# A change to a kernel

A Trainium2 kernel in raw Bass. Each change is traced through the code before it is run; then its result is given, and at the end why.

## The inputs

From the reference program:

~~~python
D_MODEL = 1024
BATCH = 1
SEQ = 256
DEPTH = 2
CHUNK = 64
Q_BLOCK = 128
CONV_WIDTH = 1024
CONV_GROUPS = 16
CONV_K = 3
MLA_HEADS = 16
QK_NOPE = 64
QK_ROPE = 32
V_DIM = 64
Q_LORA = 256
KV_LORA = 128
ROPE_THETA = 10000.0
N_BRANCH = 2
D_FF_DENSE = 2816
N_EXPERTS = 8
TOP_K = 2
D_FF_EXPERT = 1792
N_DENSE = (DEPTH + 1) // 2
N_MOE = DEPTH // 2
EPS = 1e-6
IN_SIZES = (CONV_WIDTH, CONV_WIDTH, CONV_WIDTH, Q_LORA, KV_LORA + QK_ROPE, N_BRANCH * D_MODEL)
IN_COLS = sum(IN_SIZES)
kernel_name = "hybrid_shortconv_mla_moe_trunk"
_drawn_inputs = setup_inputs
def setup_inputs(seed: int = 0) -> dict:
    key = jax.random.key(seed)
    ks = jax.random.split(key, 32)
    def nrm(k, shape, fan_in):
        return jax.random.normal(k, shape, jnp.float32) * (fan_in ** -0.5)
    def gain(k, shape):
        return 1.0 + 0.05 * jax.random.normal(k, shape, jnp.float32)
    x = jax.random.normal(ks[0], (BATCH, SEQ, D_MODEL), jnp.float32)
    offset = jax.random.randint(ks[1], (BATCH,), 0, 64, dtype=jnp.int32) * CHUNK
    positions = offset[:, None] + jnp.arange(SEQ, dtype=jnp.int32)[None, :]
    H = MLA_HEADS
    return {
        "x": x,
        "positions": positions,
        "norm_mix": gain(ks[2], (DEPTH, D_MODEL)),
        "w_in": nrm(ks[3], (DEPTH, D_MODEL, IN_COLS), D_MODEL),
        "b_gate": 0.02 * jax.random.normal(ks[4], (DEPTH, N_BRANCH * D_MODEL), jnp.float32),
        "conv_w": nrm(ks[5], (DEPTH, CONV_K, 1, CONV_WIDTH), CONV_K),
        "w_conv_out": nrm(ks[6], (DEPTH, CONV_WIDTH, D_MODEL), CONV_WIDTH),
        "norm_q": gain(ks[7], (DEPTH, Q_LORA)),
        "norm_kv": gain(ks[8], (DEPTH, KV_LORA)),
        "w_uq": nrm(ks[9], (DEPTH, Q_LORA, H * (QK_NOPE + QK_ROPE)), Q_LORA),
        "w_ukv": nrm(ks[10], (DEPTH, KV_LORA, H * (QK_NOPE + V_DIM)), KV_LORA),
        "w_attn_out": nrm(ks[11], (DEPTH, H * V_DIM, D_MODEL), H * V_DIM),
        "w_mix_out": nrm(ks[12], (DEPTH, D_MODEL, D_MODEL), D_MODEL),
        "norm_ffn": gain(ks[13], (DEPTH, D_MODEL)),
        "dense_w_gate": nrm(ks[14], (N_DENSE, D_MODEL, D_FF_DENSE), D_MODEL),
        "dense_w_up": nrm(ks[15], (N_DENSE, D_MODEL, D_FF_DENSE), D_MODEL),
        "dense_w_down": nrm(ks[16], (N_DENSE, D_FF_DENSE, D_MODEL), D_FF_DENSE),
        "router_w": nrm(ks[17], (N_MOE, D_MODEL, N_EXPERTS), D_MODEL),
        "moe_w_gate": nrm(ks[18], (N_MOE, N_EXPERTS, D_MODEL, D_FF_EXPERT), D_MODEL),
        "moe_w_up": nrm(ks[19], (N_MOE, N_EXPERTS, D_MODEL, D_FF_EXPERT), D_MODEL),
        "moe_w_down": nrm(ks[20], (N_MOE, N_EXPERTS, D_FF_EXPERT, D_MODEL), D_FF_EXPERT),
        "norm_final": gain(ks[21], (D_MODEL,)),
    }
def setup_inputs(seed=0):
    import zlib
    import numpy as np
    out = dict(_drawn_inputs(seed))
    spreads = {}
    factors = {'norm_q': 2.828, 'norm_kv': 3.466}
    for name, (base, spread) in spreads.items():
        noise = np.random.default_rng([zlib.crc32(name.encode()), seed]).standard_normal(out[name].shape)
        drawn = base * np.exp(spread * noise) if base else spread * noise
        out[name] = __import__('jax').numpy.asarray(drawn.astype(out[name].dtype))
    for name, factor in factors.items():
        out[name] = (out[name] * factor).astype(out[name].dtype)
    return out
~~~

## The kernel

This version passes the check below. Parts that the changes do not touch are left out, as marked.

~~~python
from contextlib import ExitStack
import concourse.bass as bass
import numpy as np
from concourse import mybir
F32 = mybir.dt.float32
F32R = mybir.dt.float32r
I32 = mybir.dt.int32
U32 = mybir.dt.uint32
ACT = mybir.ActivationFunctionType
ALU = mybir.AluOpType
AX = mybir.AxisListType.X
ds = bass.ds
P = 128
D = 1024
KC = D // P
S = 256
NT = S // P
DEPTH = 2
CHUNK = 64
CONV_K = 3
# ... lines 21 to 25 left out
LC = (Q_LORA + KV_LORA) // P
F_DENSE, F_EXPERT, EXPERTS = 2816, 1792, 8
# ... lines 28 to 40 left out
MIX = (0, MIXER + DENSE)
FFN = (MIXER, 2 * MIXER + DENSE)
# ... lines 43 to 61 left out
HN, HK = HALF // 2, HALF // P
GU_N = 2 * KC
STEPS = 2 * EXPERTS
ROUNDS = 2
RAW_SLOTS, W_SLOTS, SLOT_W = 12, 6, 1024
GRANULES = [(r, k, n) for r in range(ROUNDS) for k in range(STEPS + 1) for n in range(GU_N + HK)
# ... lines 68 to 91 left out
def build_trunk(nc, x, positions, norm_mix, w_in, b_gate, conv_w, w_conv_out, norm_q, norm_kv, w_uq, w_ukv,
# ... lines 93 to 95 left out
    with ctx:
        sizeof = 4
        at = [(nc.sbuf_base + 31) // 32 * 32]
        def place(name, shape, dt=F32):
            t = nc.alloc_sbuf_tensor_at(name, shape, dt, offset=at[0])
            at[0] += (int(np.prod(shape[1:])) * sizeof + 31) // 32 * 32
            return t
        def regions(*groups):
            start, end, got = at[0], at[0], []
            for group in groups:
                at[0] = start
                got += [place(*t) for t in group]
                end = max(end, at[0])
            at[0] = end
            return got
        def sem(name):
            return ctx.enter_context(nc.semaphore(name))
        raw = place("raw", [P, 2, 3, SLOT])
        w_hi = place("w_hi", [P, 3, SLOT], F32R)
        w_lo = place("w_lo", [P, 3, SLOT], F32R)
        h = place("h", [P, NT, D])
        aT_hi = place("aT_hi", [P, KC, S], F32R)
        aT_lo = place("aT_lo", [P, KC, S], F32R)
        ident = place("ident", [P, P])
        mask = place("mask", [P, 3 * P])
        cos = place("cos", [P, NT, RH])
        sin = place("sin", [P, NT, RH])
        COL_LAT_GAIN, COL_NORM = DEPTH * CONV_K * KC, DEPTH * (CONV_K * KC + LC)
# ... lines 124 to 131 stand in the diff
        small = place("small", [P, 64])
        sq_sum, var = small[:, 0:2], small[:, 2:4]
        rstd = [small[:, 42 + 2 * N:44 + 2 * N] for N in range(2 * DEPTH + 1)]
# ... lines 135 to 140 left out
        mixed, y_hi, y_lo = regions(
            [("mixed", [P, NT, D])],
            [("y_hi", [P, D], F32R), ("y_lo", [P, D], F32R)])
        gates, xn_hi, xn_lo = regions(
            [("gates", [P, NT, 2 * D])],
            [("xn_hi", [P, NT, D], F32R), ("xn_lo", [P, NT, D], F32R)])
# ... lines 147 to 153 stand in the diff
             ("hT_hi_buf", [P, HALF], F32R), ("hT_lo_buf", [P, HALF], F32R),
             ("rt", [P, NT, 11, EXPERTS]),
# ... lines 156 to 163 stand in the diff
        hT_hi, hT_lo = (b[:, 0:HC * S].rearrange("p (c s) -> p c s", s=S) for b in (hT_hi_buf, hT_lo_buf))
# ... lines 165 to 170 stand in the diff
        x_hiT, x_loT = (aT_hi, bT_hi), (aT_lo, bT_lo)
        rope_t = mixed[:, 0, :].rearrange("p (n h d) -> p n h d", n=4, h=HEADS)
        assert at[0] <= nc.sbuf_usable_end, at[0] - nc.sbuf_usable_end
        bank = [ctx.enter_context(nc.psum_tensor(f"bank{i}", [P, NB], F32)) for i in range(8)]
        B_QK, B_S, B_PT, B_O = 4, 5, 6, 7
        B_T = 4
        B_LAT, B_LT = 4, 6
        raw_in = [sem(f"raw_in{j}") for j in range(3)]
        hi_made = [sem(f"hi_made{j}") for j in range(3)]
        lo_made = [sem(f"lo_made{j}") for j in range(3)]
        used = [sem(f"used{j}") for j in range(3)]
        h_in = [sem(f"h_in{t}") for t in range(NT)]
        rows_in, gain_in, bias_in, router_in, pos_in = (sem(n) for n in (
            "rows_in", "gain_in", "bias_in", "router_in", "pos_in"))
        ident_made, consts_made, cols_tr, cols_made = (sem(n) for n in ("ident_made", "consts_made", "cols_tr", "cols_made"))
        sq_act, sq_dve, rstd_made, xs_made = (sem(n) for n in ("sq_act", "sq_dve", "rstd_made", "xs_made"))
        tr_made, tr_hi, tr_lo = (sem(n) for n in ("tr_made", "tr_hi", "tr_lo"))
        out_made, act_out, dve_out = sem("out_made"), [sem("act_out0"), sem("act_out1")], [sem("dve_out0"), sem("dve_out1")]
        lat_squared, lat_rstd_made, lat_scaled, lat_tr, lat_hi, lat_lo = (sem(n) for n in (
            "lat_squared", "lat_rstd_made", "lat_scaled", "lat_tr", "lat_hi", "lat_lo"))
        z_made, z_tr, z_in, b_tr, prod_made, prod_hi, prod_lo = (sem(n) for n in (
            "z_made", "z_tr", "z_in", "b_tr", "prod_made", "prod_hi", "prod_lo"))
        heads_ready, kv_act, qk_tr, qk_in, s_made, max_made, p_made, p_tr, p_in, o_made, o_in = (sem(n) for n in (
            "heads_ready", "kv_act", "qk_tr", "qk_in", "s_made", "max_made", "p_made", "p_tr", "p_in", "o_made", "o_in"))
        inv_made, gate_made, m_made = (sem(n) for n in ("inv_made", "gate_made", "m_made"))
        gu_made, silu_made, hid_made, hid_tr, hT_hi_made, hT_lo_made, h_new = (sem(n) for n in (
            "gu_made", "silu_made", "hid_made", "hid_tr", "hT_hi_made", "hT_lo_made", "h_new"))
        xn_hi_made, xn_lo_made, chosen_made, ranks_made, iota_made, flag_made, sel_made, x_hi_tr, x_lo_tr, x_hi_in, x_lo_in, selT_tr, selT_in, y_hi_made, y_lo_made, back_made = (
            sem(n) for n in ("xn_hi_made", "xn_lo_made", "chosen_made", "ranks_made", "iota_made", "flag_made", "sel_made", "x_hi_tr", "x_lo_tr",
                             "x_hi_in", "x_lo_in", "selT_tr", "selT_in", "y_hi_made", "y_lo_made", "back_made"))
# ... lines 201 to 208 stand in the diff
        B_XHI, B_XLO = (4, 5, 6, 7), (2, 3, 0, 1)
        B_BACK = (4, 5, 6, 7)
        OUTS = 1 + PAIRS
# ... lines 212 to 216 left out
        def wait_residual(eng, N):
            if N == 0:
                for t in range(NT):
                    eng.wait_ge(h_in[t], 16)
            elif N % 2:
                for t in range(NT):
                    wait_read(eng, N // 2, PAIRS - 1, t)
            else:
                eng.wait_ge(h_new, (4, 4 + 4 * EXPERTS)[N // 2 - 1])
# ... lines 226 to 231 left out
        def norm_gain_col(N, c):
            at_col = COL_NORM + (N % 2 * DEPTH + N // 2) * KC + c
            return cols[:, at_col:at_col + 1]
# ... lines 235 to 242 left out
                eng.wait_ge(used[j], MIX[L] + b + 1)
        def wait_pair_free(eng, L, pair, t):
            if pair >= 2:
# ... lines 246 to 251 stand in the diff
            kind, n, q = what
            if kind == "hidden":
                eng.wait_ge(e_hT_lo_made, 2 * (STEPS * r + n) + q + 1)
# ... lines 255 to 258 left out
            elif kind == "sel":
# ... lines 260 to 262 left out
        def second_round(eng, round_of, after=None):
# ... lines 264 to 271 left out
        def _(sp):
            loaded_reg = sp.alloc_register("loaded")
            def load(b, j, first, parts, settled=False):
# ... lines 275 to 280 left out
                if settled or b >= 2:
                    sp.wait_ge(lo_made[j], b - 1)
# ... lines 283 to 308 left out
            for L in range(DEPTH):
# ... lines 310 to 331 left out
                else:
                    def expert_loads(r):
                        for i in range(PER_ROUND * r, PER_ROUND * (r + 1)):
                            _, k, n = GRANULES[i]
                            if RAW_BEFORE[i] is None:
                                s = (i + RAW_SLOTS // 2) % RAW_SLOTS
                                sp.wait_ge(lo_made[s % 6 // 2], MIX[1] + (BLK_MIX, BLK_MIX + 1)[s < RAW_SLOTS // 2] + 1)
                            else:
                                sp.wait_ge(e_lo_made, RAW_BEFORE[i] + 1)
                            if n < GU_N:
                                w, c, col = (moe_w_gate, moe_w_up)[n // KC][0], n % KC, k % 2 * HALF
                                src = w[k // 2, c * P:(c + 1) * P, col:col + HALF]
                            else:
                                row = ((k - 1) % 2 * HK + n - GU_N) * P
                                src = moe_w_down[0][(k - 1) // 2, row:row + P, :]
                            sp.dma_start(raw_of(i), src).then_inc(e_raw_in[i % RAW_SLOTS], 16)
# ... lines 348 to 354 stand in the diff
        def _(pool):
            links = [0]
            def link(ins):
                links[0] += 1
                ins.then_inc(pool_link, 1)
                pool.wait_ge(pool_link, links[0])
            for t in range(NT):
                pool.dma_start(pos_i[:, t:t + 1], positions[0, t * P:(t + 1) * P].rearrange("(p o) -> p o", o=1)).then_inc(pos_in, 16)
            link(pool.memset(ident[:, :], 0.0))
            pool.affine_select(out=ident[:, :], in_=ident[:, :], compare_op=ALU.not_equal, fill=1.0, base=0,
                               pattern=[[-1, P]], channel_multiplier=1).then_inc(ident_made, 1)
# ... lines 366 to 369 left out
            pool.memset(lat_scale[:, 0:2], 1.0 / Q_LORA)
            pool.memset(lat_scale[:, 2:4], 1.0 / KV_LORA)
            inv_freq = np.float32(THETA) ** (-np.arange(0, ROPE, 2, dtype=np.float32) / np.float32(ROPE))
# ... lines 373 to 394 stand in the diff
                link(pool.tensor_tensor(lat_rstd, lat_var, minus_half, ALU.pow))
                pool.wait_ge(rstd_made, 2 * L + 1)
                for n in range(2):
                    pool.tensor_tensor(lat_rstd[:, 2 * n:2 * n + 2], lat_rstd[:, 2 * n:2 * n + 2], rstd[2 * L],
# ... lines 399 to 415 stand in the diff
                act.wait_ge(raw_in[j], raw_value(b, j, first))
                if settled or b >= 1:
                    act.wait_ge(used[j], b)
                act.activation(w_hi[:, j, 0:n], raw[:, b % 2, j, 0:n], ACT.Copy).then_inc(hi_made[j], 1)
            def his(L, b):
                first = MIX[L] if b < MIXER else FFN[L]
                for j in range(3 if b < MIXER else 2):
                    hi(MIX[L] + b, j, mixer_sizes(b)[j], first)
            def square_tile(N):
                wait_residual(act, N)
                act.activation(xs[:, 0, :], h[:, 0, :], ACT.Square, accum_out=sq_sum[:, 0:1]).then_inc(sq_act, 1)
            def transposed_hi(use, dst, banks=range(4)):
                for n in banks:
                    act.wait_ge(tr_made, 4 * use + n + 1)
                    act.activation(dst[:, 2 * n:2 * n + 2, :], bank[B_T + n][:, :].rearrange("p (c s) -> p c s", s=S),
                                   ACT.Copy).then_inc(tr_hi, 1)
            def residual_hi(N, use, halves):
                for n in (n for u in halves for n in (2 * u, 2 * u + 1)):
                    act.wait_ge(tr_made, 4 * use + n + 1)
                    for x in range(2):
                        last = act.activation(aT_hi[:, 2 * n + x, :], bank[B_T + n][:, x * S:(x + 1) * S], ACT.Copy,
                                              scale=norm_gain_col(N, 2 * n + x))
                    last.then_inc(tr_hi, 1)
            def out_copy(L, pair, dst):
                for t in range(NT):
                    wait_out(act, L, pair, t)
                    act.activation(dst(t), bank[2 * (pair % 2) + t][:, :], ACT.Copy,
                                   scale=rstd[2 * L][:, t:t + 1] if pair < PAIR_UQ else 1.0).then_inc(act_out[t], 1)
            def mixer(L):
# ... lines 445 to 466 left out
                for t in range(NT):
                    act.activation(mixed[:, t, LAT - ROPE:LAT], bank[B_LAT + t][:, LAT - ROPE:LAT], ACT.Copy,
                                   scale=rstd[2 * L][:, t:t + 1]).then_inc(lat_scaled, 1)
                act.wait_ge(lat_rstd_made, 2 * (L + 1))
                for t in range(NT):
                    for n, (a, b) in enumerate(((0, Q_LORA), (Q_LORA, Q_LORA + KV_LORA))):
                        act.activation(mixed[:, t, a:b], bank[B_LAT + t][:, a:b], ACT.Copy,
                                       scale=lat_rstd[:, 2 * n + t:2 * n + t + 1]).then_inc(lat_scaled, 1)
                for p in range(6):
# ... lines 476 to 481 left out
                    if p == 1:
                        for c in range(LC):
                            act.wait_ge(lat_tr, 2 * L + (1 if c < 2 else 2))
                            act.activation(lT_hi[:, c, :], bank[B_LT + c // 2][:, c % 2 * S:(c % 2 + 1) * S], ACT.Copy,
                                           scale=latent_gain_col(L, c)).then_inc(lat_hi, 1)
# ... lines 487 to 517 left out
                for n in range(HEADS + 3):
# ... lines 519 to 532 left out
                    if 2 <= n <= HEADS + 1:
# ... lines 534 to 536 left out
                        act.activation(pT[:, :], bank[B_PT][:, 0:3 * P], ACT.Copy).then_inc(p_in, 1)
# ... lines 538 to 553 left out
                if L == 0:
                    hi(B + MIXER, 0, SLOT, FFN[0])
                    residual_hi(1, 3, (0,))
                    hi(B + MIXER, 1, SLOT, FFN[0])
                    residual_hi(1, 3, (1,))
# ... lines 559 to 575 stand in the diff
                    act.activation(sg[:, t, :], bank[B_GU + t][:, 0:HB], ACT.Silu,
                                   scale=rstd[1][:, t:t + 1]).then_inc(silu_made, 1)
            def hidden_hi(fb):
                act.wait_ge(hid_tr, fb + 1)
                act.activation(hT_hi[:, :, :], bank[B_HT][:, :].rearrange("p (c s) -> p c s", s=S), ACT.Copy).then_inc(hT_hi_made, 1)
            def ffn_step(F, fb, first, ahead):
                hi(F - 1, 2, SLOT, first, True)
                hidden_hi(fb - 1)
                if ahead:
                    hi(F + 1, 0, SLOT, first, True)
                    silu(F, fb)
                    hi(F + 1, 1, SLOT, first, True)
            act.dma_start(rowc[0:COL_LAT_GAIN, :], conv_w.rearrange("l k o (c p) -> (l k o c) p", p=P)).then_inc(rows_in, 16)
            r = COL_LAT_GAIN
            for part in (norm_q, norm_kv, norm_mix, norm_ffn):
                n = DEPTH * part.shape[1] // P
# ... lines 592 to 599 stand in the diff
            act.wait_ge(rstd_made, 2)
            silu(F, 0)
            hi(F + 1, 1, SLOT, F, True)
# ... lines 603 to 605 left out
            hi(F + DENSE - 1, 2, SLOT, F, True)
            silu(F + DENSE - 1, DENSE - 1)
            hi(MIX[1], 0, LAT_SIZES[0], MIX[1])
# ... lines 609 to 620 stand in the diff
                               ACT.Copy).then_inc(x_hi_in, 1)
            def pair_lo(r, p, q, b):
                act.wait_ge(x_lo_tr, 4 * (EXPERTS // 2 * r + p) + q + 1)
                act.activation(x_loT[p % 2][:, 2 * q:2 * q + 2, :], bank[b][:, :].rearrange("p (c s) -> p c s", s=S),
                               ACT.Copy).then_inc(x_lo_in, 1)
            def sel_transposed(r, p, b):
                act.wait_ge(selT_tr, EXPERTS // 2 * r + p + 1)
                act.activation(selT[:, p % 2, :, :], bank[b][:, :].rearrange("p (x s) -> p x s", s=S), ACT.Copy).then_inc(selT_in, 1)
            def expert_silu(r, k):
                act.wait_ge(e_used, SEQ[r, k, KC - 1] + 1)
                if r or k:
                    act.wait_ge(e_hid_made, 2 * (STEPS * r + k))
                for u in range(2):
                    act.activation(sg_buf[:, u * HN:(u + 1) * HN], bank[B_GATE[u]][:, 0:HN], ACT.Silu).then_inc(e_silu_made, 1)
            def hidden_hi_half(r, k, q, b):
                act.wait_ge(e_hid_tr, 2 * (STEPS * r + k) + q + 1)
                c0, c1 = ((0, 4), (4, HK))[q]
                act.activation(hT_hi_buf[:, c0 * P:c1 * P], bank[b][:, 0:(c1 - c0) * P], ACT.Copy).then_inc(e_hT_hi_made, 1)
            def output_hi(r, e):
                act.wait_ge(e_used, SEQ[r, 2 * e + 2, GU_N + HK - 1] + 1)
                for u in range(2):
                    act.activation(y_hi[:, u * NB:(u + 1) * NB], bank[B_Y[u]][:, :], ACT.Copy).then_inc(y_hi_made, 1)
# ... lines 643 to 674 left out
        def _(dve):
            links = [0]
            def link(*ins):
                for i in ins:
                    links[0] += 1
                    i.then_inc(dve_link, 1)
                dve.wait_ge(dve_link, links[0])
            def lo(b, j, n):
                dve.wait_ge(hi_made[j], b + 1)
                dve.tensor_tensor(w_lo[:, j, 0:n], raw[:, b % 2, j, 0:n], w_hi[:, j, 0:n].bitcast(F32),
                                  ALU.subtract).then_inc(lo_made[j], 1)
# ... lines 686 to 688 left out
            def square_tile(N):
                wait_residual(dve, N)
                dve.tensor_tensor_reduce(out=xs[:, 1, :], in0=h[:, 1, :], in1=h[:, 1, :], scale=1.0, scalar=0.0,
# ... lines 692 to 698 stand in the diff
            def transposed_lo(use, dst, dst_hi, banks=range(4)):
                for n in banks:
                    dve.wait_ge(tr_hi, 4 * use + n + 1)
                    dve.tensor_tensor(dst[:, 2 * n:2 * n + 2, :], bank[B_T + n][:, :].rearrange("p (c s) -> p c s", s=S),
                                      dst_hi[:, 2 * n:2 * n + 2, :].bitcast(F32), ALU.subtract).then_inc(tr_lo, 1)
            def residual_lo(N, use, halves):
                for n in (n for u in halves for n in (2 * u, 2 * u + 1)):
                    dve.wait_ge(tr_hi, 4 * use + n + 1)
                    for x in range(2):
                        last = dve.scalar_tensor_tensor(out=aT_lo[:, 2 * n + x, :], in0=bank[B_T + n][:, x * S:(x + 1) * S],
                                                        scalar=norm_gain_col(N, 2 * n + x),
                                                        in1=aT_hi[:, 2 * n + x, :].bitcast(F32), op0=ALU.mult, op1=ALU.subtract)
                    last.then_inc(tr_lo, 1)
            def heads_of(t, d):
                return t.rearrange("p (h d) -> p h d", d=d)
            def rotary_table():
# ... lines 715 to 729 left out
                dve.tensor_scalar(ang[:, 1], ang[:, 0], 0.5, None, ALU.mult).then_inc(angle_made, 1)
# ... lines 731 to 741 left out
            def mixer(L):
# ... lines 743 to 863 left out
                for u in range(2):
                    for t in range(NT):
                        wait_out(dve, L, PAIR_ATT + u, t)
                        g_b, m = gates[:, t, D + u * NB:D + (u + 1) * NB], mixed[:, t, u * NB:(u + 1) * NB]
                        dve.tensor_tensor(g_b, g_b, bank[2 * ((PAIR_ATT + u) % 2) + t][:, :], ALU.mult).then_inc(dve_out[t], 1)
                        wait_read(dve, L, PAIR_ATT + u, t)
                        dve.tensor_tensor(m, m, g_b, ALU.add).then_inc(m_made, 1)
# ... lines 871 to 876 left out
                def add_mixed(u):
                    for t in range(NT):
                        wait_out(dve, L, PAIR_MIX + u, t)
                        part = h[:, t, u * NB:(u + 1) * NB]
                        dve.tensor_tensor(part, part, bank[2 * ((PAIR_MIX + u) % 2) + t][:, :], ALU.add).then_inc(dve_out[t], 1)
# ... lines 882 to 885 left out
                if L == 0:
                    lo(B + MIXER, 0, SLOT)
                    residual_lo(1, 3, (0,))
                    add_mixed(1)
# ... lines 890 to 905 stand in the diff
                    dve.scalar_tensor_tensor(out=hid[:, t, :], in0=bank[B_GU + t][:, HB:2 * HB], scalar=rstd[1][:, t:t + 1],
                                             in1=sg[:, t, :], op0=ALU.mult, op1=ALU.mult).then_inc(hid_made, 1)
            def hidden_lo(fb):
                dve.wait_ge(hT_hi_made, fb + 1)
                dve.tensor_tensor(hT_lo[:, :, :], bank[B_HT][:, :].rearrange("p (c s) -> p c s", s=S),
                                  hT_hi[:, :, :].bitcast(F32), ALU.subtract).then_inc(hT_lo_made, 1)
            def ffn_step(F, fb, ahead):
                lo(F - 1, 2, SLOT)
                hidden_lo(fb - 1)
                if ahead:
# ... lines 916 to 924 stand in the diff
            dve.wait_ge(rstd_made, 2)
            hidden(0)
            lo(F + 1, 1, SLOT)
# ... lines 928 to 932 left out
            hidden_lo(DENSE - 1)
            lo(MIX[1], 0, LAT_SIZES[0])
            lo(MIX[1], 1, LAT_SIZES[1])
# ... lines 936 to 986 stand in the diff
                dve.tensor_copy(flag[:, :], small[:, 41:42]).then_inc(flag_made, 1)
            def output_lo(E):
                for u in range(2):
                    dve.wait_ge(y_hi_made, 2 * E + u + 1)
                    dve.tensor_tensor(y_lo[:, u * NB:(u + 1) * NB], bank[B_Y[u]][:, :], y_hi[:, u * NB:(u + 1) * NB].bitcast(F32),
                                      ALU.subtract).then_inc(y_lo_made, 1)
            def add_output(E, e, q, b):
                dve.wait_ge(back_made, 4 * E + q + 1)
                part = h[:, q // 2, q % 2 * NB:(q % 2 + 1) * NB]
                dve.scalar_tensor_tensor(out=part, in0=bank[b][:, :], scalar=expert_gate[:, q // 2, e:e + 1],
                                         in1=part, op0=ALU.mult, op1=ALU.add).then_inc(h_new, 1)
            def expert_hidden(r, k):
                for u in range(2):
                    part = slice(u * HN, (u + 1) * HN)
                    dve.wait_ge(e_silu_made, 2 * (STEPS * r + k) + u + 1)
                    dve.tensor_tensor(hid_buf[:, part], sg_buf[:, part], bank[B_UP[u]][:, 0:HN], ALU.mult).then_inc(e_hid_made, 1)
            def hidden_lo_half(r, k, q, b):
                dve.wait_ge(e_hT_hi_made, 2 * (STEPS * r + k) + q + 1)
                c0, c1 = ((0, 4), (4, HK))[q]
# ... lines 1006 to 1020 stand in the diff
                        expert_lo(i)
                def between(k, n):
# ... lines 1023 to 1030 left out
                    if k % 4 == 1 and n == 4 and k < STEPS - 4:
                        dve.wait_ge(selT_tr, EXPERTS // 2 * r + k // 4 + 1)
                        choose(r, k // 4 + 1)
# ... lines 1034 to 1049 left out
        def _(pe):
            def product(dst, x_hi, x_lo, b_hi, b_lo, start, stop):
                pe.matmul(dst, x_hi, b_hi, start=start, stop=False)
                pe.matmul(dst, x_hi, b_lo, start=False, stop=False)
                return pe.matmul(dst, x_lo, b_hi, start=False, stop=stop)
            def tile(m, c, t):
                return m[:, c, t * P:(t + 1) * P]
# ... lines 1057 to 1277 left out
            for j in range(2):
                pe.wait_ge(tr_lo, 12 + 2 * j + 2)
                gate_up(F, 0, j, residual_half(0, 1) if j == 0 else None)
            ffn_step(F + 1, 1, True)
            with pe.Fori(2, DENSE) as i:
                ffn_step(F + i, i, False)
# ... lines 1284 to 1310 stand in the diff
                    for t in range(NT):
                        last = pe.matmul(bank[b][:, c * S:(c + 1) * S], src[:, t, (2 * q + c) * P:(2 * q + c + 1) * P],
                                         sel[:, t, :], start=t == 0, stop=t == 1)
                last.then_inc(made, 1)
            def transpose_sel(b):
                for x in range(2):
                    for t in range(NT):
                        last = pe.transpose(bank[b][:, x * S + t * P:x * S + (t + 1) * P], sel[:, t, x * P:(x + 1) * P].bitcast(F32),
                                            ident[:, :])
# ... lines 1320 to 1423 left out
~~~

## The check

Each version is built for the chip and then run in the instruction-level simulator with its race detector on. The run must end, and the outputs must be finite and agree with the reference within bounds. A version can fail by a data race, a semaphore race, a deadlock, NaN or inf, wrong values, a read of memory that it has not written, or a refusal by the build. The simulator fills memory that was never written with NaN and refuses most reads of bytes that still belong to an earlier tile.

## Change 1, to the kernel above

~~~diff
--- before.py
+++ after.py
@@ -124,8 +124,6 @@
         NCOL = COL_NORM + 2 * DEPTH * KC
         cols = place("cols", [P, NCOL])
         rwt = place("rwt", [P, KC * EXPERTS])
-        rw_hi = place("rw_hi", [P, KC * EXPERTS], F32R)
-        rw_lo = place("rw_lo", [P, KC * EXPERTS], F32R)
         expert_gate = place("expert_gate", [P, NT, EXPERTS])
         rope_k = place("rope_k", [P, 4, NT, RH])
         k_rope = place("k_rope", [P, NT, ROPE])
@@ -147,7 +145,7 @@
         xs, lT_hi, lT_lo = regions(
             [("xs", [P, NT, D])],
             [("lT_hi", [P, LC, S], F32R), ("lT_lo", [P, LC, S], F32R)])
-        (proj, zT, q, k, v, sg_buf, hid_buf, hT_hi_buf, hT_lo_buf, rt, gain, sel, selT, slot_no, token_slot, chosen, tri, ones, counts, flag, iota_i, ang, turns, rowc, pos_i, posf, freq) = regions(
+        (proj, zT, q, k, v, sg_buf, hid_buf, hT_hi_buf, hT_lo_buf, rt, gain, sel, selT, slot_no, token_slot, chosen, tri, ones, tri_r, ones_r, counts, flag, iota_i, ang, turns, rowc, pos_i, posf, freq) = regions(
             [("proj", [P, 3, NT, D]), ("zT", [P, KC, S])],
             [("q", [P, NT, HEADS * QK]), ("k", [P, NT, HEADS * QK]), ("v", [P, NT, HEADS * VD])],
             [("sg_buf", [P, HALF]), ("hid_buf", [P, HALF]),
@@ -156,8 +154,8 @@
              ("gain", [P, D]),
              ("sel", [P, NT, 2 * P], F32R),
              ("selT", [P, 2, 2, S], F32R),
-             ("slot_no", [P, S]), ("token_slot", [P, NT, EXPERTS]), ("chosen", [P, NT, EXPERTS]),
-             ("tri", [P, P]), ("ones", [P, P]), ("counts", [P, 8]), ("flag", [P, 1], I32), ("iota_i", [P, S], I32)],
+             ("slot_no", [P, S]), ("token_slot", [P, NT, EXPERTS]), ("chosen", [P, NT, EXPERTS], F32R),
+             ("tri", [P, P]), ("ones", [P, P]), ("tri_r", [P, P], F32R), ("ones_r", [P, P], F32R), ("counts", [P, 8]), ("flag", [P, 1], I32), ("iota_i", [P, S], I32)],
             [("ang", [P, 4, NT, RH]), ("turns", [P, 4, NT, RH]), ("rowc", [NCOL, P]),
              ("pos_i", [P, NT], I32), ("posf", [P, NT]), ("freq", [P, RH])])
         sg, hid = (b[:, 0:NT * HB].rearrange("p (t n) -> p t n", n=HB) for b in (sg_buf, hid_buf))
@@ -165,6 +163,7 @@
         raw_slot = raw[:, :, :, :].rearrange("p a j (u n) -> p (a j u) n", n=SLOT_W)
         hi_slot, lo_slot = (b[:, :, :].rearrange("p j (u n) -> p (j u) n", n=SLOT_W) for b in (w_hi, w_lo))
         acc = proj[:, 1, :, :].rearrange("p t (c s) -> p (t c) s", s=S)
+        hT = mixed[:, :, :].rearrange("p t (c s) -> p (t c) s", s=S)
         bT_hi, bT_lo, qkT, s_buf, p_buf, pT = regions(
             [("bT_hi", [P, KC, S], F32R), ("bT_lo", [P, KC, S], F32R)],
             [("qkT", [P, 2 * S]), ("s_buf", [P, 3 * P]), ("p_buf", [P, 3 * P]), ("pT", [P, 3 * P])])
@@ -201,8 +200,8 @@
         e_raw_in = [sem(f"e_raw_in{s}") for s in range(RAW_SLOTS)]
         e_hi_made, e_lo_made, e_used, e_silu_made, e_hid_made, e_hid_tr, e_hT_hi_made, e_hT_lo_made = (sem(n) for n in (
             "e_hi_made", "e_lo_made", "e_used", "e_silu_made", "e_hid_made", "e_hid_tr", "e_hT_hi_made", "e_hT_lo_made"))
-        logitsT_made, logitsT_in, logits_made, lmax_made, lexp_made, rw_hi_made, rw_lo_made, angle_made, sines_made = (sem(n) for n in (
-            "logitsT_made", "logitsT_in", "logits_made", "lmax_made", "lexp_made", "rw_hi_made", "rw_lo_made", "angle_made", "sines_made"))
+        logits_made, lmax_made, lexp_made, rw_scaled, hT_act, hT_dve, ones_made, angle_made, sines_made = (sem(n) for n in (
+            "logits_made", "lmax_made", "lexp_made", "rw_scaled", "hT_act", "hT_dve", "ones_made", "angle_made", "sines_made"))
         down_made, dve_link, pool_link, stored = (sem(n) for n in ("down_made", "dve_link", "pool_link", "stored"))
         B_GU, B_HT = 4, 6
         B_X, B_Y, B_GATE, B_UP = (2, 3), (0, 1), (4, 5), (6, 7)
@@ -246,6 +245,9 @@
                 wait_read(eng, L, pair - 2, t)
         def raw_of(i):
             return raw_slot[:, (i + RAW_SLOTS // 2) % RAW_SLOTS, 0:granule_width(GRANULES[i][2])]
+        def granule_scale(i):
+            n = GRANULES[i][2]
+            return norm_gain_col(3, n % KC) if n < GU_N else 1.0
         def w_of(slots, i):
             return slots[:, i % W_SLOTS, 0:granule_width(GRANULES[i][2])]
         def wait_x_read(eng, r, what):
@@ -348,7 +350,7 @@
                     expert_loads(0)
                     second_round(sp, expert_loads)
             for t in range(NT):
-                sp.wait_ge(xs_made, NT + t + 1)
+                sp.wait_ge(xs_made, t + 1)
                 sp.dma_start(out[0, t * P:(t + 1) * P, :], xs[:, t, :]).then_inc(stored, 16)
             sp.wait_ge(stored, 16 * NT)
         @block.gpsimd
@@ -373,22 +375,19 @@
             for n in range(RH):
                 last = pool.memset(freq[:, n:n + 1], float(inv_freq[n]))
             last.then_inc(consts_made, 1)
-            def norm_root(N, next_gain):
+            def norm_root(N):
                 pool.wait_ge(sq_act, N + 1)
                 pool.wait_ge(sq_dve, N + 1)
                 link(pool.tensor_scalar(var, sq_sum, 1.0 / D, EPS, ALU.mult, ALU.add))
                 pool.tensor_tensor(rstd[N], var, minus_half[:, 0:2], ALU.pow).then_inc(rstd_made, 1)
-                if next_gain is not None:
-                    pool.wait_ge(xs_made, NT)
-                    pool.dma_start(gain[:, :], next_gain.partition_broadcast(P)).then_inc(gain_in, 16)
-            norm_root(0, None)
+            norm_root(0)
             pool.dma_start(rwt[:, :].rearrange("p (c e) -> p c e", e=EXPERTS),
                            router_w[0].rearrange("(c p) e -> p c e", p=P)).then_inc(router_in, 16)
             pool.dma_start(gates[:, 0, :], b_gate[0].partition_broadcast(P)).then_inc(bias_in, 16)
             pool.dma_start(gates[:, 1, :], b_gate[0].partition_broadcast(P)).then_inc(bias_in, 16)
             for L in range(DEPTH):
                 if L:
-                    norm_root(2 * L, None)
+                    norm_root(2 * L)
                 pool.wait_ge(lat_squared, 4 * (L + 1))
                 link(pool.tensor_tensor(lat_var, lat_sq, lat_scale, ALU.mult))
                 link(pool.tensor_scalar(lat_var, lat_var, EPS, None, ALU.add))
@@ -399,17 +398,17 @@
                                        ALU.mult).then_inc(lat_rstd_made, 1)
                 pool.wait_ge(o_made, HEADS * (L + 1))
                 if L == 1:
-                    pool.dma_start(gain[:, :], norm_ffn[L].partition_broadcast(P)).then_inc(gain_in, 16)
-                    pool.iota(iota_i[:, :], pattern=[[1, S]], base=0, channel_multiplier=0).then_inc(iota_made, 1)
+                    pool.dma_start(gain[:, :], norm_final.partition_broadcast(P)).then_inc(gain_in, 16)
+                    pool.iota(iota_i[:, :], pattern=[[1, S]], base=1, channel_multiplier=0).then_inc(iota_made, 1)
                     link(pool.memset(ones[:, :], 1.0))
                     pool.affine_select(out=tri[:, :], in_=ones[:, :], compare_op=ALU.is_ge, fill=0.0, base=0,
                                        pattern=[[1, P]], channel_multiplier=-1).then_inc(iota_made, 1)
-                norm_root(2 * L + 1, None if L == 0 else norm_final)
+                norm_root(2 * L + 1)
                 if L == 0:
                     pool.wait_ge(m_made, 4)
                     for t in range(NT):
                         pool.dma_start(gates[:, t, :], b_gate[1].partition_broadcast(P)).then_inc(bias_in, 16)
-            norm_root(4, None)
+            norm_root(4)
         @block.scalar
         def _(act):
             def hi(b, j, n, first, settled=False):
@@ -559,17 +558,24 @@
                 else:
                     for i in range(2):
                         expert_hi(i)
-                    residual_hi(3, 7, (0,))
-                    for i in range(2, W_SLOTS):
+                    residual_copies((0, 1))
+                    for i in range(2, 5):
                         expert_hi(i)
-                    residual_hi(3, 7, (1,))
+                    square_tile(3)
+                    residual_copies((2,))
+                    expert_hi(5)
+            def residual_copies(banks):
+                for n in banks:
+                    act.wait_ge(tr_made, 28 + n + 1)
+                    act.activation(hT[:, 2 * n:2 * n + 2, :], bank[B_T + n][:, :].rearrange("p (c s) -> p c s", s=S),
+                                   ACT.Copy).then_inc(hT_act, 1)
             def expert_hi(i):
                 act.wait_ge(e_raw_in[i % RAW_SLOTS], 16 * (i // RAW_SLOTS + 1))
                 if W_BEFORE[i] is None:
                     act.wait_ge(used[i // 2], MIX[1] + BLK_MIX + 2)
                 else:
                     act.wait_ge(e_used, W_BEFORE[i] + 1)
-                act.activation(w_of(hi_slot, i), raw_of(i), ACT.Copy).then_inc(e_hi_made, 1)
+                act.activation(w_of(hi_slot, i), raw_of(i), ACT.Copy, scale=granule_scale(i)).then_inc(e_hi_made, 1)
             def silu(F, fb):
                 for t in range(NT):
                     act.wait_ge((gu_made, used[1])[t], (fb + 1, F + 1)[t])
@@ -592,8 +598,6 @@
                 act.dma_start(rowc[r:r + n, :], part.rearrange("l (c p) -> (l c) p", p=P)).then_inc(rows_in, 16)
                 r += n
             mixer(0)
-            act.wait_ge(router_in, 16)
-            act.activation(rw_hi[:, :], rwt[:, :], ACT.Copy).then_inc(rw_hi_made, 1)
             square_tile(1)
             F = FFN[0]
             hi(F + 1, 0, SLOT, F, True)
@@ -609,12 +613,12 @@
             hidden_hi(DENSE - 1)
             hi(MIX[1], 1, LAT_SIZES[1], MIX[1])
             mixer(1)
-            square_tile(3)
+            act.wait_ge(rstd_made, 4)
             for t in range(NT):
-                act.wait_ge(xs_made, t + 1)
-                act.activation(xn_hi[:, t, :], xs[:, t, :], ACT.Copy).then_inc(xn_hi_made, 1)
+                act.activation(xn_hi[:, t, :], h[:, t, :], ACT.Copy, scale=rstd[3][:, t:t + 1]).then_inc(xn_hi_made, 1)
             act.wait_ge(lmax_made, 1)
-            act.activation(rt[:, :, 5, 0:1], rt[:, :, 4, 0:1], ACT.Exp).then_inc(lexp_made, 1)
+            for t in range(NT):
+                act.activation(rt[:, t, 5, 0:1], rt[:, t, 4, 0:1], ACT.Exp, scale=rstd[3][:, t:t + 1]).then_inc(lexp_made, 1)
             def pair_hi(r, p, q, b):
                 act.wait_ge(x_hi_tr, 4 * (EXPERTS // 2 * r + p) + q + 1)
                 act.activation(x_hiT[p % 2][:, 2 * q:2 * q + 2, :], bank[b][:, :].rearrange("p (c s) -> p c s", s=S),
@@ -692,7 +696,7 @@
                                          op0=ALU.mult, op1=ALU.add, accum_out=sq_sum[:, 1:2]).then_inc(sq_dve, 1)
             def scale_tokens(N):
                 dve.wait_ge(rstd_made, N + 1)
-                dve.wait_ge(gain_in, 16 * (N - 2))
+                dve.wait_ge(gain_in, 16)
                 for t in range(NT):
                     dve.scalar_tensor_tensor(out=xs[:, t, :], in0=h[:, t, :], scalar=rstd[N][:, t:t + 1], in1=gain[:, :],
                                              op0=ALU.mult, op1=ALU.mult).then_inc(xs_made, 1)
@@ -890,16 +894,26 @@
                     lo(B + MIXER, 1, SLOT)
                     residual_lo(1, 3, (1,))
                 else:
-                    for i in range(2):
-                        expert_lo(i)
-                    residual_lo(3, 7, (0,))
-                    for i in range(2, 4):
+                    dve.wait_ge(iota_made, 2)
+                    link(dve.tensor_copy(slot_no[:, :], iota_i[:, :]))
+                    link(dve.tensor_scalar(iota_e[:, :, :], slot_no[:, 0:EXPERTS].unsqueeze(1).to_broadcast([P, NT, EXPERTS]),
+                                           -1.0, None, ALU.add))
+                    dve.tensor_copy(tri_r[:, :], tri[:, :]).then_inc(ones_made, 1)
+                    dve.tensor_copy(ones_r[:, :], ones[:, :]).then_inc(ones_made, 1)
+                    for i in range(4):
                         expert_lo(i)
                     add_mixed(1)
-                    residual_lo(3, 7, (1,))
+                    square_tile(3)
+                    dve.wait_ge(tr_made, 32)
+                    dve.tensor_copy(hT[:, 6:8, :], bank[B_T + 3][:, :].rearrange("p (c s) -> p c s", s=S)).then_inc(hT_dve, 1)
             def expert_lo(i):
                 dve.wait_ge(e_hi_made, i + 1)
-                dve.tensor_tensor(w_of(lo_slot, i), raw_of(i), w_of(hi_slot, i).bitcast(F32), ALU.subtract).then_inc(e_lo_made, 1)
+                if GRANULES[i][2] < GU_N:
+                    dve.scalar_tensor_tensor(out=w_of(lo_slot, i), in0=raw_of(i), scalar=granule_scale(i),
+                                             in1=w_of(hi_slot, i).bitcast(F32), op0=ALU.mult, op1=ALU.subtract).then_inc(e_lo_made, 1)
+                else:
+                    dve.tensor_tensor(w_of(lo_slot, i), raw_of(i), w_of(hi_slot, i).bitcast(F32),
+                                      ALU.subtract).then_inc(e_lo_made, 1)
             def hidden(fb):
                 for t in range(NT):
                     dve.wait_ge(silu_made, 2 * fb + t + 1)
@@ -916,9 +930,13 @@
                     lo(F + 1, 0, SLOT)
                     hidden(fb)
                     lo(F + 1, 1, SLOT)
+            lg, mx, ix, ixf, df, w1, w2 = (rt[:, :, n, :] for n in range(7))
+            iota_e, chose1, chose2 = (rt[:, :, n, :] for n in (8, 9, 10))
             mixer(0)
-            dve.wait_ge(rw_hi_made, 1)
-            dve.tensor_tensor(rw_lo[:, :], rwt[:, :], rw_hi[:, :].bitcast(F32), ALU.subtract).then_inc(rw_lo_made, 1)
+            dve.wait_ge(router_in, 16)
+            first = COL_NORM + (DEPTH + 1) * KC
+            dve.tensor_tensor(rwt[:, :].rearrange("p (c e) -> p c e", e=EXPERTS), rwt[:, :].rearrange("p (c e) -> p c e", e=EXPERTS),
+                              cols[:, first:first + KC].unsqueeze(2).to_broadcast([P, KC, EXPERTS]), ALU.mult).then_inc(rw_scaled, 1)
             square_tile(1)
             F = FFN[0]
             lo(F + 1, 0, SLOT)
@@ -936,51 +954,38 @@
             for t in range(NT):
                 add_down(t, 0)
             mixer(1)
-            square_tile(3)
-            scale_tokens(3)
-            lg, mx, ix, ixf, df, w1, w2, pick = (rt[:, :, n, :] for n in range(8))
-            iota_e, chose1, chose2 = (rt[:, :, n, :] for n in (8, 9, 10))
-            for i in range(4, W_SLOTS):
-                expert_lo(i)
-            dve.wait_ge(logitsT_made, 1)
-            dve.tensor_copy(hid[0:EXPERTS, 0, :], bank[2][0:EXPERTS, 0:S]).then_inc(logitsT_in, 1)
             dve.wait_ge(logits_made, 1)
-            link(*[dve.tensor_scalar(lg[:, t, :], bank[t][:, 0:EXPERTS], rstd[3][:, t:t + 1], None, ALU.mult) for t in range(NT)])
-            link(*[dve.memset(iota_e[:, :, n:n + 1], float(n)) for n in range(EXPERTS)])
+            link(*[dve.tensor_copy(lg[:, t, :], bank[2 + t][:, 0:EXPERTS]) for t in range(NT)])
             link(*[dve.max(mx[:, t, :], lg[:, t, :]) for t in range(NT)])
             link(*[dve.max_index(ix[:, t, :].bitcast(U32), mx[:, t, :], lg[:, t, :]) for t in range(NT)])
             link(dve.tensor_copy(ixf, ix.bitcast(U32)))
+            link(*[dve.tensor_tensor(chose, iota_e, ixf[:, :, n:n + 1].to_broadcast([P, NT, EXPERTS]), ALU.is_equal)
+                   for n, chose in enumerate((chose1, chose2))])
+            dve.tensor_tensor(chosen[:, :, :], chose1, chose2, ALU.add).then_inc(chosen_made, 1)
             dve.tensor_tensor(df[:, :, 0:1], mx[:, :, 1:2], mx[:, :, 0:1], ALU.subtract).then_inc(lmax_made, 1)
-            for t in range(NT):
-                dve.tensor_scalar(chose1[:, t, :], iota_e[:, t, :], ixf[:, t, 0:1], None, ALU.is_equal).then_inc(dve_link, 1)
-                dve.tensor_scalar(chose2[:, t, :], iota_e[:, t, :], ixf[:, t, 1:2], None, ALU.is_equal).then_inc(dve_link, 1)
-            links[0] += 2 * NT
-            dve.wait_ge(dve_link, links[0])
-            dve.tensor_tensor(chosen[:, :, :], chose1, chose2, ALU.add).then_inc(chosen_made, 1)
-            dve.wait_ge(lexp_made, 1)
-            link(dve.tensor_scalar(w1[:, :, 1:2], w1[:, :, 0:1], 1.0, None, ALU.add))
-            link(dve.reciprocal(w1[:, :, 2:3], w1[:, :, 1:2]))
-            link(dve.tensor_tensor(w1[:, :, 3:4], w1[:, :, 0:1], w1[:, :, 2:3], ALU.mult))
-            for t in range(NT):
-                link(dve.tensor_scalar(pick[:, t, :], iota_e[:, t, :], ixf[:, t, 0:1], w1[:, t, 2:3], ALU.is_equal, ALU.mult),
-                     dve.tensor_scalar(w2[:, t, :], iota_e[:, t, :], ixf[:, t, 1:2], w1[:, t, 3:4], ALU.is_equal, ALU.mult))
-                link(dve.tensor_tensor(expert_gate[:, t, :], pick[:, t, :], w2[:, t, :], ALU.add))
-            dve.wait_ge(iota_made, 2)
-            link(dve.tensor_copy(slot_no[:, :], iota_i[:, :]))
+            def split_tokens(t):
+                dve.wait_ge(xn_hi_made, t + 1)
+                dve.scalar_tensor_tensor(out=xn_lo[:, t, :], in0=h[:, t, :], scalar=rstd[3][:, t:t + 1],
+                                         in1=xn_hi[:, t, :].bitcast(F32), op0=ALU.mult, op1=ALU.subtract).then_inc(xn_lo_made, 1)
+            dve.wait_ge(rstd_made, 4)
+            split_tokens(0)
             dve.wait_ge(chosen_made, 1)
             dve.wait_ge(ranks_made, 1)
-            for t in range(NT):
-                link(dve.tensor_tensor(token_slot[:, t, :], chosen[:, t, :], bank[t][:, EXPERTS:2 * EXPERTS], ALU.mult))
-            link(dve.tensor_scalar(token_slot[:, :, :], token_slot[:, :, :], -1.0, None, ALU.add))
+            link(dve.tensor_tensor(token_slot[:, :, :], chosen[:, :, :].bitcast(F32),
+                                   bank[0][:, 0:NT * EXPERTS].rearrange("p (t e) -> p t e", e=EXPERTS), ALU.mult))
+            def gate_weights():
+                dve.wait_ge(lexp_made, NT)
+                link(dve.tensor_scalar(w1[:, :, 1:2], w1[:, :, 0:1], 1.0, None, ALU.add))
+                link(dve.reciprocal(w1[:, :, 2:3], w1[:, :, 1:2]))
+                link(dve.tensor_tensor(w1[:, :, 3:4], w1[:, :, 0:1], w1[:, :, 2:3], ALU.mult))
+                link(*[dve.tensor_scalar(w2[:, t, :], chose1[:, t, :], w1[:, t, 2:3], None, ALU.mult) for t in range(NT)])
+                link(*[dve.scalar_tensor_tensor(out=expert_gate[:, t, :], in0=chose2[:, t, :], scalar=w1[:, t, 3:4], in1=w2[:, t, :],
+                                                op0=ALU.mult, op1=ALU.add) for t in range(NT)])
             def choose(r, p):
                 for x in range(2):
                     for t in range(NT):
                         dve.tensor_scalar(sel[:, t, x * P:(x + 1) * P], slot_no[:, r * P:(r + 1) * P],
                                           token_slot[:, t, 2 * p + x:2 * p + x + 1], None, ALU.is_equal).then_inc(sel_made, 1)
-            def split_tokens():
-                for t in range(NT):
-                    dve.wait_ge(xn_hi_made, t + 1)
-                    dve.tensor_tensor(xn_lo[:, t, :], xs[:, t, :], xn_hi[:, t, :].bitcast(F32), ALU.subtract).then_inc(xn_lo_made, 1)
             def count_overflow():
                 link(dve.reduce_max(small[:, 40:41], counts[:, :], AX))
                 link(dve.tensor_scalar(small[:, 41:42], small[:, 40:41], float(P), None, ALU.is_gt))
@@ -1006,15 +1011,17 @@
                 dve.tensor_tensor(hT_lo_buf[:, c0 * P:c1 * P], bank[b][:, 0:(c1 - c0) * P],
                                   hT_hi_buf[:, c0 * P:c1 * P].bitcast(F32), ALU.subtract).then_inc(e_hT_lo_made, 1)
             def experts(r):
-                if r == 0:
-                    link(dve.tensor_copy(counts[:, :], bank[0][:, 2 * EXPERTS:3 * EXPERTS]))
                 choose(r, 0)
                 if r == 0:
-                    split_tokens()
+                    split_tokens(1)
+                    link(dve.tensor_copy(counts[:, :], bank[0][:, 2 * EXPERTS:3 * EXPERTS]))
                 for q, b in enumerate(B_XLO):
                     dve.wait_ge(x_lo_tr, 4 * (EXPERTS // 2 * r) + q + 1)
                     dve.tensor_copy(x_loT[0][:, 2 * q:2 * q + 2, :], bank[b][:, :].rearrange("p (c s) -> p c s", s=S)).then_inc(x_lo_in, 1)
                 if r == 0:
+                    for i in range(4, W_SLOTS):
+                        expert_lo(i)
+                    gate_weights()
                     count_overflow()
                 else:
                     for i in range(PER_ROUND, PER_ROUND + W_SLOTS):
@@ -1284,27 +1291,26 @@
             hidden_transposes(DENSE - 1)
             last_down(F + DENSE - 1, DENSE - 1)
             mixer(1)
-            pe.wait_ge(rw_lo_made, 1)
-            for c in range(KC):
-                if c == KC // 2:
+            pe.wait_ge(rw_scaled, 1)
+            for u in range(2):
+                if u:
                     residual_half(1, 1)()
-                pe.wait_ge(tr_lo, 28 + c // 2 + 1)
-                e8 = slice(c * EXPERTS, (c + 1) * EXPERTS)
-                last = product(bank[2][0:EXPERTS, 0:S], rw_hi[:, e8], rw_lo[:, e8], aT_hi[:, c, :], aT_lo[:, c, :],
-                               c == 0, c == KC - 1)
-            last.then_inc(logitsT_made, 1)
-            pe.wait_ge(logitsT_in, 1)
+                for c in range(4 * u, 4 * u + 4):
+                    if c < 6:
+                        pe.wait_ge(hT_act, c // 2 + 1)
+                    else:
+                        pe.wait_ge(hT_dve, 1)
+                    for t in range(NT):
+                        last = pe.matmul(bank[2 + t][:, 0:EXPERTS], tile(hT, c, t), rwt[:, c * EXPERTS:(c + 1) * EXPERTS],
+                                         start=c == 0, stop=c == KC - 1)
+            last.then_inc(logits_made, 1)
+            pe.wait_ge(ones_made, 2)
+            pe.wait_ge(chosen_made, 1)
+            pe.matmul(bank[0][:, 0:EXPERTS], tri_r[:, :], chosen[:, 0, :], start=True, stop=True)
+            pe.matmul(bank[0][:, EXPERTS:2 * EXPERTS], ones_r[:, :], chosen[:, 0, :], start=True, stop=False)
+            pe.matmul(bank[0][:, EXPERTS:2 * EXPERTS], tri_r[:, :], chosen[:, 1, :], start=False, stop=True)
             for t in range(NT):
-                last = pe.transpose(bank[t][:, 0:EXPERTS], hid[0:EXPERTS, 0, t * P:(t + 1) * P], ident[0:EXPERTS, 0:EXPERTS])
-            last.then_inc(logits_made, 1)
-            pe.wait_ge(chosen_made, 1)
-            pe.wait_ge(iota_made, 2)
-            ranks = slice(EXPERTS, 2 * EXPERTS)
-            pe.matmul(bank[0][:, ranks], tri[:, :], chosen[:, 0, :], start=True, stop=True)
-            pe.matmul(bank[1][:, ranks], ones[:, :], chosen[:, 0, :], start=True, stop=False)
-            pe.matmul(bank[1][:, ranks], tri[:, :], chosen[:, 1, :], start=False, stop=True)
-            for t in range(NT):
-                last = pe.matmul(bank[0][:, 2 * EXPERTS:3 * EXPERTS], ones[:, :], chosen[:, t, :], start=t == 0, stop=t == 1)
+                last = pe.matmul(bank[0][:, 2 * EXPERTS:3 * EXPERTS], ones_r[:, :], chosen[:, t, :], start=t == 0, stop=t == 1)
             last.then_inc(ranks_made, 1)
             def gather(r, p, q, b, src, made):
                 for c in range(2):
~~~

### Trace

1. Diff, in order.
- `rw_hi`, `rw_lo` go; `tri_r`, `ones_r` (F32R) arrive and `chosen` turns F32R. `hT` is a view of `mixed`.
- Semaphores: `rw_scaled`, `hT_act`, `hT_dve`, `ones_made` replace the logitsT and rw ones. `granule_scale` is new.
- SP's store waits `xs_made` t+1. Pool loads only `norm_final` into `gain`; iota base is 1.
- ACT: `residual_copies`, earlier `square_tile(3)`, scaled `expert_hi`, `xn_hi` from `h`, Exp scaled by `rstd[3]`.
- DVE: early iota work, `square_tile(3)`, bank 7 copy, scaled `expert_lo`, in-place `rwt` scaling, a new routing chain, `split_tokens(t)`, deferred `gate_weights` and `expert_lo(4..5)`, and the `counts` copy moved.
- PE: fp32 logits into banks 2 and 3, ranks and counts in bank 0.

2. Space. The q/k/v group is 12288+12288+8192 = 32768 bytes. The expert group is 4*3584 + 704 + 4096 + 2048 + 4096 + 1024 + 64 + 64 + 4*512 + 32 + 32 + 1024 = 29568, so the region does not grow. The loss of two 256-byte tiles shrinks the total.

3. Do early writes to `iota_i`, `tri`, `tri_r` hit live `v` or `gain` bytes? Pool waits `o_made` 32 first, and DVE waits `iota_made` 2. Every attention product has then read `v`. `ones_made` reaches 2 before PE reads `tri_r`. Closed.

4. Does `hT` overwrite live `mixed`? ACT writes chunks 0..1 after `tr_made` 29. The Trainium skill's tensor-engine page states that matmuls start and complete in program order, so transposes of `mixed` counted by use 6 are complete by then. The view has 2*4 = 8 chunks of 256. ACT copies banks 4, 5, 6 to chunks 0..5; DVE copies bank 7 to 6..7. PE waits `hT_act` 1, 2, 3 and `hT_dve` 1. All bytes are written before being read.

5. Logits banks 2 and 3 against `add_mixed(1)`. The replaced product wrote bank 2 after `tr_lo` 29, which precedes `add_mixed(1)` on DVE, so bank 2 cannot belong to u=1; u=1 uses 0 and 1, and u=0 uses 2 and 3. `hT_act` 1 follows transposes holding both token tiles of half 0, after both `add_mixed(0)` reads. Writing 2 and 3 is ordered. Ranks in bank 0 come after `tr_made` 32, which needs the second half of `h`.

6. Deadlock walk. ACT: hi 0, 1; copies 0, 1 (`tr_made` 30); hi 2..4; square; copy 2; hi 5. DVE: lo 0..3 needs `e_hi_made` 4, then `add_mixed(1)`, square, bank 7 copy. PE does c=0..3 on `hT_act` 2, then `residual_half(1, 1)()`. ACT's square waits for DVE's additions, which need only hi 0..3. Pool reaches `norm_root(3)` with sq counts 4 and 4. No cycle. Lo 4..5 come later, after `x_lo_tr` waits; gathers do not need those weights.

7. Scales. `norm_gain_col(3, c)` is COL_NORM+24+c; `first` is COL_NORM+(2+1)*8, the same. Gate and up granules use c = n % KC, as the loader does; down granules use 1.0. Hi is the rounded product and lo the remainder. Tokens are h*rstd, so gain enters once. Router logits lack rstd, which is positive, so the choice holds; Exp multiplies the difference by rstd.

8. Ranks. `slot_no` is 1..256, `iota_e` is 0..7. The inclusive triangle gives ranks from 1; unchosen gives 0, matching no slot. Round 0 matches 1..128, round 1 matches 129..256. In bank 0 columns 0:8 finish, then 8:16 start and accumulate, then 16:24 start. Each `start` clears bits, not data, by the PSUM page of the Trainium skill, and no group is open at that moment. Zeros and ones are exact in F32R.

9. DVE dependences. `lg`, `mx`, `ix`, `ixf`, chose pair are each linked. `chosen` is read after `chosen_made`. `df` is signalled by `lmax_made`; `gate_weights` waits `lexp_made` 2. `token_slot` is linked before `choose`. Closed.

10. `gain_in` gets one DMA, value 16, and `scale_tokens(4)` waits 16. `xs_made` counts 1, 2 for the store. Closed.

11. Who protects bank 0 columns 16:24 until they are copied? Before, `link(dve.tensor_copy(counts...))` stood first in `experts(0)`, so `sel_made` from `choose` implied the copy was complete. Now the order is `choose(r, 0)` (four `sel_made`), `split_tokens(1)` (`xn_lo_made` 2), then the copy.

12. Who writes bank 0 next? `B_XLO` is (2, 3, 0, 1), so low gather q=2 writes all 512 columns of bank 0 with `start=t == 0`. Its inputs are `sel` and `xn_lo`, ready at `sel_made` 4 and `xn_lo_made` 2. Both increments come before the copy in DVE's order. The copy itself increments only `dve_link`.

13. Could a later DVE increment order them? The next ones are `x_lo_in`, each behind `x_lo_tr`; the first needs gather q=0. PE would have to wait `x_lo_in` before q=2, though banks 2, 3, 0, 1 are distinct and need no such wait. `e_lo_made` 5 comes after all four low copies, and those wait `x_lo_tr` 4, so it cannot gate q=2. PE's gather waits stand in left-out lines, but they are unchanged, and the old protection came through `sel_made`.

14. Does timing hide it? PE does four matmuls on bank 2 and four on bank 3 before bank 0, so the small copy probably ends first. That is not an ordering: PE and DVE are separate engines, and the PSUM page of the Trainium skill asks for a semaphore guard by bank and quadrant. A race detector needs an edge, and the printed lines give none.

15. Other bank 0 reads: the `token_slot` product is linked before `choose`, so it is covered by `sel_made`. Logits reads of 2 and 3 are linked before `chosen_made`. Only the `counts` copy lost its cover.

16. Weighing. The arithmetic, space and waits of the router rewrite hold. The moved `counts` read of bank 0 against the low gather's write is unordered on the printed lines, and would be met as a race at the first expert gathers. The left-out PE waits leave some doubt. The forecast is a data race on PSUM bank 0.

Verdict before the run: it fails with a data race (chance of passing: 30 in 100).

### Result

The version failed with a data race.

~~~text
PsumBankConflict: PSUM bank conflict (core 0): PE WRITE(bank0) and the earlier DVE READ(bank0) both use PSUM bank 0, partitions 0-31, and nothing orders them: the earlier instruction is DVE instruction #641 and engine PE is only synchronized with DVE instructions through #640.
Prior Instruction I-7039 : DVE TensorCopy out=[dt.float32@counts_94_set:[[8, 128], [1, 8]]] in=[dt.float32@bank0_set+16:[[512, 128], [1, 8]]]  update:S[dve_link]++1
Current Instruction I-12198 :  PE Matmult out=[dt.float32@bank0_set:[[512, 128], [1, 256]]] in=[dt.float32r@sel_85_set:[[512, 128], [1, 256]], dt.float32r@xn_lo_70_set+512:[[2048, 128], [1, 128]]] start_tensor_calc=True stop_tensor_calc=False tile_size=(128, 128) tile_position=(0, 0) 
~~~

## Trying a fix

Steps 11 to 13 found it. The earlier access is DVE #641, the `counts` TensorCopy reading bank0 columns 16:24; the write is I-12198, a low gather reading `sel` and `xn_lo`. PE is synchronized only through DVE #640, evidently `split_tokens(1)`. The copy must complete before `xn_lo_made` reaches 2.

~~~diff
--- before.py
+++ after.py
@@ -1014,6 +1014,6 @@
                 choose(r, 0)
                 if r == 0:
+                    link(dve.tensor_copy(counts[:, :], bank[0][:, 2 * EXPERTS:3 * EXPERTS]))
                     split_tokens(1)
-                    link(dve.tensor_copy(counts[:, :], bank[0][:, 2 * EXPERTS:3 * EXPERTS]))
                 for q, b in enumerate(B_XLO):
                     dve.wait_ge(x_lo_tr, 4 * (EXPERTS // 2 * r) + q + 1)
~~~

`link` waits for the copy before `split_tokens(1)` raises `xn_lo_made` to 2, so the low gather's existing synchronization then covers the bank 0 read. `choose(r, 0)` still runs first, and no count or tile size changes. Likely risks are a left-out PE write to bank 0 behind `sel_made` alone, or a later fault in the deferred `gate_weights` and `expert_lo` work that the early stop hid. Neither shows in the printed lines, so a pass is favoured. Chance of passing: 78 in 100.

The patched version passed the check.

The pass confirms that the copy's order against the low gather was the fault the check met; the patched version was not run on a chip. The patch cures it: `link` completes the read before `split_tokens(1)` can raise `xn_lo_made`. `split_tokens(1)` now waits for the copy, and the router rewrite stays whole. That #640 is `split_tokens(1)` follows from the printed order, in which it stands just before the copy. That PE waits for `xn_lo_made` 2 before it writes bank 0 rests on left-out lines; the message and the pass support it.

## Why change 1 failed

The rule is the one that step 14 names: guard PSUM by bank and quadrant, with a semaphore. Before the change, the linked copy had completed before any `sel_made` of `choose(0, 0)`, so every gather that waited on the selection was behind it.

The page named there reports that a TensorE write overlapping a VectorE read raises `PSUM_COLLISION` and mostly spoils the read. A run on a chip would go wrong whenever the two overlap. The eight low-gather matmuls on banks 2 and 3 may hide it (not run), but they order nothing. If the copy came after the write, `counts` would hold gather values.

The trace in hindsight. The forecast was right. Steps 11 and 12 decided it, and they hold. The message confirms the bank, the engine pair and `dve_link` as the copy's only update.

Steps 4 and 5 lean partly on left-out transposes and pair reads, and step 13 on left-out PE waits. The result settles the doubt of step 13: PE's knowledge of DVE ends one instruction before the copy. The patched version keeps the router rewrite with only the copy moved, and the check met no fault in the `hT` overlay, the rank arithmetic or the wait order.

To carry over. When a PSUM read is moved later on its engine, find the last semaphore increment that the next writer of that bank waits on, directly or through another engine, and check that the read completes before it; a link that only its own engine waits on does not by itself hold the writer.
